# A change to a kernel

A Trainium2 kernel in raw Bass. Each change is traced through the code before it is run; then its result is given, and at the end why.

## The inputs

From the reference program:

~~~python
D_MODEL = 1024
BATCH = 1
SEQ = 512
DEPTH = 2
CHUNK = 64
Q_BLOCK = 128
N_HEADS = 4
HEAD_DIM = 128
BRANCH_W = N_HEADS * HEAD_DIM
RET_DK = HEAD_DIM
RET_DV = HEAD_DIM
GLA_DK = HEAD_DIM // 2
GLA_DV = HEAD_DIM
GLA_LOWRANK = 16
GLA_TAU = 16.0
FOX_D = HEAD_DIM
N_BRANCH = 3
D_FF = 2816
CONV_W = 3
ROPE_BASE = 10000.0
EPS = 1e-6
IN_SPLITS = (
    N_HEADS * RET_DK, N_HEADS * RET_DK, N_HEADS * RET_DV, N_HEADS * RET_DV,
    N_HEADS * GLA_DK, N_HEADS * GLA_DK, N_HEADS * GLA_DV, GLA_LOWRANK, N_HEADS * GLA_DV,
    N_HEADS * FOX_D, N_HEADS * FOX_D, N_HEADS * FOX_D, N_HEADS,
)
IN_W = sum(IN_SPLITS)
F32 = jnp.float32
N_MIXERS = 2
POOL_WINDOWS = (2, 4, 8, 16)
N_POOL_GROUPS = len(POOL_WINDOWS)
POOL_GROUP_DIM = D_MODEL // N_POOL_GROUPS
HEAD_DIM_2 = 64
N_HEADS_2 = D_MODEL // HEAD_DIM_2
D_ATTN = N_HEADS_2 * HEAD_DIM_2
ATTN_PATTERNS = ((128, 1), (512, 4), (2048, 16))
N_ATTN_GROUPS = len(ATTN_PATTERNS)
ROPE_THETA = 10000.0
NEG_INF = -1e30
def setup_inputs(seed=0):
    out = dict(first_inputs(seed))
    for name, value in second_inputs(seed + 1).items():
        if name != "x":
            out[name + "_2"] = value
    return out
def setup_inputs(seed=0):
    import zlib
    import numpy as np
    out = dict(_drawn_inputs(seed))
    spreads = {}
    factors = {'norm1_g': 4.917,
     'norm2_g': 5.738,
     'b_gla_a': 6.53,
     'b_fox_f': 6.911,
     'ret_norm_g': 8.0,
     'gla_norm_g': 8.0,
     'q_norm_g': 8.0,
     'k_norm_g': 8.0,
     'b_mg': 8.0,
     'b_conv': 8.0,
     'norm_mix_2': 8.0,
     'norm_ffn_2': 8.0,
     'pool_scale_2': 8.0,
     'attn_w_qkv_2': 3.392,
     'attn_w_out_2': 3.322}
    for name, (base, spread) in spreads.items():
        noise = np.random.default_rng([zlib.crc32(name.encode()), seed]).standard_normal(out[name].shape)
        drawn = base * np.exp(spread * noise) if base else spread * noise
        out[name] = jnp.asarray(drawn.astype(out[name].dtype))
    for name, factor in factors.items():
        out[name] = (out[name] * factor).astype(out[name].dtype)
    return out
~~~

## The kernel

This version passes the check below. Parts that the changes do not touch are left out, as marked.

~~~python
from contextlib import ExitStack
from itertools import chain
import concourse.bass as bass
import numpy as np
from concourse import mybir
F32 = mybir.dt.float32
F32R = mybir.dt.float32r
ALU = mybir.AluOpType
ACT = mybir.ActivationFunctionType
AXX = mybir.AxisListType.X
S = 512
D = 1024
# ... lines 13 to 104 left out
    def up(self, *keys):
        self.n += self.step
        for key in keys:
            key = key if isinstance(key, tuple) else (key,)
            if self.sure:
                assert self.table[key] == self.n, (self.sem, key)
            else:
                assert key not in self.table, key
            self.table[key] = self.n
        return self.sem, self.step
    def at(self, *key):
        if self.sure:
            return self.sem, self.table[key]
        return self.sem, 1
# ... lines 119 to 123 left out
    def wait_ge(self, *waits):
        for w in waits:
            if w is None:
                continue
            sem, value = w
            if self.met.get(id(sem), 0) < value:
                self.met[id(sem)] = value
                self.e.wait_ge(sem, value)
# ... lines 132 to 136 left out
class Marks:
    def __init__(self, sem):
        self.const = Mark(sem("const_set"))
        self.dense = Mark(sem("dense_product"))
        self.attn = Mark(sem("attention_product"))
# ... lines 142 to 146 left out
        self.aattn = Mark(sem("act_attention"))
        self.anorm = Mark(sem("act_norm"))
        self.vtake = Mark(sem("dve_evicted"))
        self.vattn = Mark(sem("dve_attention"))
# ... lines 151 to 170 left out
        self.I, self.T, self.out, self.m, self.raw, self.t, self.bank = I, T, out, marks, raw, t, bank
# ... lines 172 to 186 left out
        self.e, self.q, self.K, self.m, self.t, self.bank, self.I = e, Waits(e), K, K.m, K.t, K.bank, K.I
# ... lines 188 to 232 left out
    P.half_left = False
    for l in range(DEPTH):
        P.layer_begins(l)
        P.order = BIG4
# ... lines 237 to 239 left out
        P.order = ["b0", "b1"]
        weave(P.ret_attention(l), beside(P.fox_inputs(l), ada, 16))
        P.order = BIG3
# ... lines 243 to 249 left out
        P.order = BIG4
# ... lines 251 to 263 left out
        P.order = BIG3
    P.order = BIG4
# ... lines 266 to 276 left out
    P.order = BIG4
# ... lines 278 to 286 left out
class TensorSteps(Steps):
    def __init__(self, e, K):
        super().__init__(e, K)
        self.free = {b: None for b in K.bank}
# ... lines 291 to 327 left out
        self.free[b] = freed()
# ... lines 329 to 397 left out
    def head_rows(self, parts, ready, keys):
        e, q, ident = self.e, self.q, self.t["ident"]
        q.wait_ge(*ready, *[self.free[b] for b, _, _ in parts])
        for j in range(4):
            for b, r, row in parts:
                c = 32 * r + j
                r = slice(32 * r, 32 * r + 32)
                mm = e.matmul(self.bank[b][:, j * 128:j * 128 + 128], bc(ident[r, c:c + 1], 128), row[r, :], start=True,
                              stop=True)
        mm.then_inc(*self.m.stat.up(*keys))
    def spread(self, cols, b, ready, key, n=4):
        e, q = self.e, self.q
        q.wait_ge(ready, self.free[b])
        for r in range(n):
            mm = e.transpose(self.bank[b][:, r * 128:r * 128 + 128], bc(cols[:, r:r + 1], 128), self.t["ident"][:, :])
        mm.then_inc(*self.m.stat.up(key))
    def sums(self, nid, hf):
# ... lines 415 to 417 left out
        q.wait_ge(m.vnorm.at("ss", nid, 6, part_of(nid, 6, hf)), m.anorm.at("sq", nid, 7, part_of(nid, 7, hf)),
# ... lines 419 to 424 left out
        self.free[b] = m.anorm.at("sd", nid, hf)
# ... lines 426 to 436 left out
    def startup(self):
        e, q, m, t = self.e, self.q, self.m, self.t
        q.wait_ge(m.const.at("eps"))
        for j, n in ((4, 56), (0, 117), (1, 66), (2, 117), (3, 66)):
            b = ("s0", "s1")[j % 2]
            q.wait_ge(self.free[b], *[p.at(0) for p in m.par], m.con.at(0))
            e.transpose(self.bank[b][:, 0:n], t["PST"][0:n, j, :], t["ident"][0:n, 0:n]).then_inc(*m.stat.up(("par", j)))
# ... lines 444 to 449 left out
    def ada_row(self, i, b, gs=range(4)):
        e, q, m, t = self.e, self.q, self.m, self.t
        out = self.bank[b]
        q.wait_ge(m.anorm.at("ca"), self.free[b])
# ... lines 454 to 473 left out
        self.free[b] = m.vnorm.at("mod", 0, i)
    def first_sums(self):
        e, q, m, t = self.e, self.q, self.m, self.t
        st = self.bank["t1"]
        q.wait_ge(m.vnorm.at("ss", 0, 6, "w"), m.anorm.at("sq", 0, 7, "w"), self.free["t1"])
# ... lines 479 to 483 left out
        self.free["t1"] = m.anorm.at("sd", 0, 1)
# ... lines 485 to 533 left out
        self.free[b] = m.vnorm.at("mod", l, q_)
    def turn_x(self, ks):
        e, q, m, t = self.e, self.q, self.m, self.t
        for k in ks:
# ... lines 538 to 540 left out
            for r in range(4):
                mm = e.transpose(self.bank[b][:, r * 128:r * 128 + 128], t["XS"][:, r, k * 128:k * 128 + 128],
                                 t["ident"][:, :])
            mm.then_inc(*m.stat.up(("x", k)))
            self.free[b] = (m.vnorm if k % 2 else m.anorm).at("x", k)
# ... lines 546 to 558 left out
        e, q, m, t, bank, free = self.e, self.q, self.m, self.t, self.bank, self.free
# ... lines 560 to 594 left out
    def fox_inputs(self, l):
        m, t, bank = self.m, self.t, self.bank
# ... lines 597 to 603 left out
        for i in range(8):
            key = ("fq", l, i) if i < 4 else ("fk", l, i - 4)
# ... lines 606 to 622 left out
    def fox_norm(self, l):
        m, t = self.m, self.t
        for h in range(4):
            if h % 2 == 0:
# ... lines 627 to 632 left out
                for i in (h, 4 + h, 1 + h, 5 + h):
                    self.free[HEAD_BANKS[2 * (i % 2) + i // 4]] = m.vattn.at("fn", l, i)
            yield None
    def fox_attention(self, l):
        e, q, m, t, bank, free = self.e, self.q, self.m, self.t, self.bank, self.free
        steps = [(h, i) for h in range(4) for i in range(4)]
        def bias(h):
            q.wait_ge(m.vtake.at("cum", l), m.room.at("fbr", l), m.vnorm.at("bothR"), free["o"])
            e.matmul(bank["o"][:, :], bc(t["bothR"][64:128, h:h + 1], 128), t["FBR"][64:128, :], start=True,
                     stop=True).then_inc(*m.attn.up(("fc", l, h)))
            free["o"] = m.aattn.at("fc", l, h)
        def score(n):
            h, i = steps[n]
# ... lines 646 to 654 stand in the diff
            h, i = steps[n]
            b = f"t{n % 2}"
            q.wait_ge(m.vattn.at("fp", l, n), free[b])
            for j in range(i + 1):
                mm = e.transpose(bank[b][:, j * 128:j * 128 + 128], t["foxP"][:, n % 3, j * 128:j * 128 + 128],
                                 t["ident"][:, :])
            mm.then_inc(*m.attn.up(("ft", l, n)))
            free[b] = m.aattn.at("ft", l, n)
        def value(h):
            q.wait_ge(m.aattn.at("ft", l, 4 * h + 3), *[m.atake.at("fv", l, r) for r in range(4)],
# ... lines 665 to 691 left out
        e, q, m, t, bank, free = self.e, self.q, self.m, self.t, self.bank, self.free
# ... lines 693 to 704 left out
        e, q, m, t, bank, free = self.e, self.q, self.m, self.t, self.bank, self.free
# ... lines 706 to 902 left out
    def attn_inputs(self):
# ... lines 904 to 908 left out
        def turn_values():
            for p in turned:
                b = self.take_bank(("avr", p))
                q.wait_ge(m.atake.at("avt", p), self.free[b])
                for n in range(4):
                    c = slice(n * 128, n * 128 + 128)
                    mm = e.transpose(self.bank[b][:, c], t["aV"][:, c], t["ident"][:, :])
# ... lines 916 to 952 left out
        e, q, m, t, bank, free = self.e, self.q, self.m, self.t, self.bank, self.free
# ... lines 954 to 963 left out
    def attn_turn(self, s):
        e, q, m, t, bank, free = self.e, self.q, self.m, self.t, self.bank, self.free
# ... lines 966 to 968 left out
        for hh in range(2):
            for j in range(nt):
                c = 128 * (hh * nt + j)
                mm = e.transpose(bank[b][:, c:c + 128], t["aP"][:, s % 3, hh, j * 128:j * 128 + 128], t["ident"][:, :])
        mm.then_inc(*m.attn.up(("at", s)))
        free[b] = m.aattn.at("at", s)
    def attn_value(self, s):
        e, q, m, t, bank, free = self.e, self.q, self.m, self.t, self.bank, self.free
# ... lines 977 to 994 left out
    def attn_order(self):
        e, q, m, t, bank, free = self.e, self.q, self.m, self.t, self.bank, self.free
        V = t["aG"]
        q.wait_ge(m.vattn.at("msum", 0), free["t1"])
        for n in range(4):
            for r in range(4):
                mm = e.matmul(bank["t1"][32 * n:32 * n + 32, r:r + 5:4], t["ident"][:, r:128:4], V[:, n:n + 5:4],
# ... lines 1002 to 1005 left out
        m, free = self.m, self.free
# ... lines 1007 to 1011 left out
    def finish(self):
        e, q, m, t, bank, free = self.e, self.q, self.m, self.t, self.bank, self.free
        def turn(r, u):
# ... lines 1015 to 1017 left out
            for k in range(4 * u, 4 * u + 4):
                q.wait_ge(m.vnorm.at("y", 1) if r >= 2 and k == 7 else m.anorm.at("y", k, part_of(8, k, r // 2)))
                mm = e.transpose(bank[b][:, (k % 4) * 128:(k % 4) * 128 + 128], t["X"][:, k, r * 128:r * 128 + 128],
                                 t["ident"][:, :])
            mm.then_inc(*m.stat.up(("turned", i)))
            free[b] = m.anorm.at("row_out", i) if u else m.vnorm.at("row_out", i)
# ... lines 1024 to 1038 left out
class ScalarSteps(Steps):
# ... lines 1040 to 1043 left out
    def split(self, n):
        e, q, m, t, K = self.e, self.q, self.m, self.t, self.K
        while self.split_to <= n and self.split_to <= max(K.chunks, default=-1):
            c = self.split_to
            self.split_to += 1
            if c in K.chunks and K.chunks[c]["split"]:
                w = K.chunks[c]["width"]
                q.wait_ge(*K.loaded(c))
                e.activation(t["hi"][:, c % NSLOT, 0:w], K.raw[:, c % NSLOT, 0:w], ACT.Copy).then_inc(*m.hi.up(c))
# ... lines 1053 to 1100 left out
    def rstd(self, st, n, width, ready, out, key):
        self.q.wait_ge(ready)
        self.e.activation(out, st[:, 0:n], ACT.Sqrt, bias=self.t["eps"][:, 0:1], scale=1.0 / width).then_inc(*key)
    def square(self, nid, d, part, ready):
# ... lines 1105 to 1107 left out
        if d == 0:
            q.wait_ge(m.stat.at("sum", nid - 1, 1) if nid else None)
            e.activation(t["SS"][:, c], t["X"][:, 0, c], ACT.Square).then_inc(*m.anorm.up(("sq", nid, 0, part)))
# ... lines 1111 to 1113 left out
        e.activation(t["SQ"][:, d % 2, c], t["X"][:, d, c], ACT.Square).then_inc(*m.anorm.up(("sq", nid, d, part)))
# ... lines 1115 to 1119 left out
    def weigh(self, nid, d, part):
        t, c = self.t, cols_of(part)
        if nid == 8 and (d, part) != (7, 1):
            self.e.activation(t["X"][:, d, c], t["X"][:, d, c], ACT.Copy,
                              scale=t["PAR"][:, 544 + d:545 + d]).then_inc(*self.m.anorm.up(("y", d, part)))
    def x_norm(self, nid):
        e, q, m, t = self.e, self.q, self.m, self.t
        B = None if nid >= 4 else t["MOD"][:, nid // 2, 24 * (nid % 2):24 * (nid % 2) + 8]
        for hf in range(2):
            b = ("t1", "s1")[hf]
            c = halves_of(hf)
            self.rstd(self.bank[b], 2, D, m.stat.at("sum", nid, hf), t["RS"][:, 2 * hf:2 * hf + 2],
                      m.anorm.up(("sd", nid, hf)))
            yield None
            for k in range(KD):
                q.wait_ge(m.vnorm.at("nt", nid, hf, k))
                if B is None:
                    e.activation(t["HH"][:, k, c], t["NT"][:, k % 4, :], ACT.Copy).then_inc(*m.anorm.up(("hh", nid, hf, k)))
                else:
                    q.wait_ge(m.vnorm.at("mods", nid // 2, nid % 2))
                    e.activation(t["HH"][:, k, c], t["NT"][:, k % 4, :], ACT.Identity,
                                 bias=B[:, k:k + 1]).then_inc(*m.anorm.up(("hh", nid, hf, k)))
                if hf == 0 and k == 3:
                    yield None
            yield None
    def startup(self):
        e, q, m, t = self.e, self.q, self.m, self.t
        q.wait_ge(m.const.at("eps"))
        e.activation(t["RS"][:, 8:9], t["eps"][:, 0:1], ACT.Silu)
# ... lines 1149 to 1156 stand in the diff
            q.wait_ge(m.vnorm.at("nt", 0, 1, k))
            e.activation(t["HH"][:, k, :], t["NT"][:, 2 * (k % 2):2 * (k % 2) + 2, :].rearrange("p h c -> p (h c)"),
                         ACT.Identity, bias=t["MOD"][:, 0, k:k + 1]).then_inc(*m.anorm.up(("hh", 0, 1, k)))
    def prologue(self):
        m, t = self.m, self.t
        self.e.activation(t["RS"][:, 9:10], t["eps"][:, 0:1], ACT.Sqrt)
        self.turn_x(range(8))
        self.split(1)
        self.rstd(self.bank["t1"], 4, D, m.stat.at("sum", 0, 1), t["RS"][:, 0:4], m.anorm.up(("sd", 0, 0), ("sd", 0, 1)))
        self.split(2)
# ... lines 1167 to 1176 left out
    def turn_x(self, ks):
        e, q, m, t = self.e, self.q, self.m, self.t
        for k in ks:
            b = ("s0", "s1", "o", "t0")[k % 4]
            if k % 2 == 0:
                q.wait_ge(m.stat.at("x", k))
                e.activation(t["X"][:, k, :], self.bank[b][:, :], ACT.Copy).then_inc(*m.anorm.up(("x", k)))
            self.square(0, k, "w", (m.vnorm if k % 2 else m.anorm).at("x", k))
# ... lines 1185 to 1188 left out
    def rope(self, key, half, scale, tmp, kept, after=None):
# ... lines 1190 to 1192 left out
        for p in range(0, 128, 2 * half):
            for d, s in ((p, p + half), (p + half, p)):
                a = e.activation(tmp[d:d + half, :], out[s:s + half, :], ACT.Copy, scale=scale)
# ... lines 1196 to 1201 left out
    def ret_values(self, l):
        e, q, m, t = self.e, self.q, self.m, self.t
        def take(r):
# ... lines 1205 to 1208 left out
            e.activation(N, N, ACT.Copy, scale=-1.0 / 128).then_inc(*m.atake.up(("rvm", l, r)))
# ... lines 1210 to 1216 left out
        e, q, m, t, bank = self.e, self.q, self.m, self.t, self.bank
# ... lines 1218 to 1228 left out
    def fox_inputs(self, l):
# ... lines 1230 to 1236 left out
        e.activation(FFT[z, :], FFT[z, :], ACT.Exp, scale=-1.0).then_inc(*m.atake.up(("fexp", l)))
        q.wait_ge(m.atake.at("fexp", l))
        e.activation(FFT[z, :], FFT[z, :], ACT.Ln, bias=t["one"][z, 0:1]).then_inc(*m.atake.up(("fln", l)))
        for i in range(8):
            key = ("fq", l, i) if i < 4 else ("fk", l, i - 4)
# ... lines 1242 to 1247 left out
            if i == 2:
                q.wait_ge(m.vtake.at("scan", l), m.room.at("fbr", l))
                e.activation(t["FBR"][z, :], FFR[z, :], ACT.Copy, scale=-1.0).then_inc(*m.atake.up(("cumh", l)))
        def take(r):
            key = ("fv", l, r)
            q.wait_ge(m.dense.at(*key), m.stat.at("fsum", l, 1))
            e.activation(t["fv"][:, r, :], self.bank[self.K.where.get(key, "b0")][:, :],
                         ACT.Copy).then_inc(*m.atake.up(key))
# ... lines 1256 to 1262 left out
    def fox_attention(self, l):
        e, q, m, t, bank = self.e, self.q, self.m, self.t, self.bank
        P, PT = t["foxP"], t["foxT"]
        CB = [t["foxC0"], t["foxC1"]]
        steps = [(h, i) for h in range(4) for i in range(4)]
        def bias(h):
            q.wait_ge(m.attn.at("fc", l, h), m.vattn.at("fm", l, 4 * (h - 2) + 3) if h >= 2 else None)
            e.activation(CB[h % 2][:, :], bank["o"][:, :], ACT.Copy).then_inc(*m.aattn.up(("fc", l, h)))
# ... lines 1271 to 1275 left out
        def turned(n):
# ... lines 1277 to 1279 left out
            q.wait_ge(m.attn.at("ft", l, n), m.attn.at("fo", l, h - 2) if h >= 2 else None)
            e.activation(dst, bank[f"t{n % 2}"][:, 0:128 * (i + 1)].rearrange("p (j c) -> p j c", c=128),
                         ACT.Copy).then_inc(*m.aattn.up(("ft", l, n)))
        def value(h):
            q.wait_ge(m.attn.at("fo", l, h))
            e.activation(t["EfH"][:, h, :], bank["o"][:, :], ACT.Copy).then_inc(*m.aattn.up(("ef", l, h)))
# ... lines 1286 to 1297 left out
    def gla_inputs(self, l):
        e, q, m, t = self.e, self.q, self.m, self.t
        def keep_k(u):
            key = ("gk", l, u)
            q.wait_ge(m.dense.at(*key))
            e.activation(t["gk"][:, 2 * u:2 * u + 2, :],
                         self.bank[self.K.where.get(key, "b0")][:, :].rearrange("p (t c) -> p t c", t=2),
                         ACT.Copy).then_inc(*m.atake.up(key))
        def keep_v(r):
            key = ("gv", l, r)
            q.wait_ge(m.dense.at(*key))
            e.activation(t["gv"][:, r, :], self.bank[self.K.where.get(key, "b0")][:, :], ACT.Copy).then_inc(*m.atake.up(key))
        yield from self.project_rows(keep_k)
        yield from self.project_wide(keep_v)
        for c in range(2):
# ... lines 1313 to 1315 left out
            e.activation(t["gq"][:, c, :], self.bank[self.K.where.get(key, "b0")][:, :], ACT.Copy,
                         scale=64 ** -0.5).then_inc(*m.atake.up(key))
    def gla_attention(self, l):
        e, q, m, t, bank = self.e, self.q, self.m, self.t, self.bank
# ... lines 1320 to 1324 left out
        for u in range(2):
            q.wait_ge(m.aattn.at("gabs", l, u))
            e.activation(TA[:, u, :], TA[:, u, :], ACT.Exp, scale=-1.0).then_inc(*m.aattn.up(("gexp", l, u)))
# ... lines 1328 to 1332 left out
        for u in range(2):
            q.wait_ge(m.attn.at("gd", l, u))
            e.activation(ED[:, u, :], bank[f"t{u}"][:, :], ACT.Exp, scale=1.0 / 16).then_inc(*m.aattn.up(("gd", l, u)))
        q.wait_ge(m.attn.at("ga", l))
        e.activation(AD[:, 0:16], bank["s0"][:, 0:16], ACT.Exp, scale=1.0 / 16).then_inc(*m.aattn.up(("ga", l)))
# ... lines 1338 to 1353 left out
    def gated(self, l, which):
# ... lines 1355 to 1357 left out
        for h in range(4):
# ... lines 1359 to 1363 left out
            e.activation(EH[:, h, :], G[:, h, :], ACT.Copy).then_inc(*m.atake.up(("gateh", l, which, h)))
    def mixing(self, l, dp, branches):
# ... lines 1366 to 1380 left out
        for d in (2 * dp, 2 * dp + 1) if n == 1 else ():
            q.wait_ge(m.vtake.at("mixed", l, d, 1))
            e.activation(t["MH"][:, d, :], t["MX"][:, d % 2, :], ACT.Copy).then_inc(*m.atake.up(("mh", l, d)))
# ... lines 1384 to 1417 left out
    def ffn_jobs(self, i, j):
        e, q, m, t = self.e, self.q, self.m, self.t
        f, b = j // 2, j // 2 % 2
        CB, PAR = t["CB"], t["PAR"]
        if j % 2:
            q.wait_ge(m.vtake.at("gateup", i, f))
            e.activation(t["FH"][:, f, :], CB[:, b, :], ACT.Copy).then_inc(*m.atake.up(("fh", i, f)))
# ... lines 1425 to 1428 left out
        if i >= 2:
            e.activation(CB[:, b, :], out[:, :], ACT.Silu).then_inc(*m.atake.up(("silu", i, f)))
# ... lines 1431 to 1433 left out
        e.activation(CB[:, b, :], out[:, :], ACT.Identity, scale=PAR[:, w2:w2 + 1],
                     bias=PAR[:, bias:bias + 1]).then_inc(*m.atake.up(("tap", i, f)))
        q.wait_ge(m.vtake.at("conv", i, f))
        e.activation(CB[:, b, :], CB[:, b, :], ACT.Silu).then_inc(*m.atake.up(("silu", i, f)))
    def ffn_up(self, i):
        yield from self.projects(range(2 * KF), (1, 3, 5, 7)[i], lambda j: self.ffn_jobs(i, j))
    def pool_mixer(self):
        e, q, m, t = self.e, self.q, self.m, self.t
        def high(d):
            q.wait_ge(m.vtake.at("mean", d))
            e.activation(t["PH"][:, d, :], self.bank[POOL_BANKS[d % 2]][:, :], ACT.Copy).then_inc(*m.atake.up(("ph", d)))
        def scaled(d):
            q.wait_ge(m.dense.at("z", d))
            e.activation(t["ZH"][:, d, :], self.bank[self.K.where.get(("z", d), "b0")][:, :], ACT.Copy,
                         scale=t["PAR"][:, 552 + d:553 + d]).then_inc(*m.atake.up(("z", d)))
        def take(j):
# ... lines 1450 to 1454 left out
            e.activation(t["U"][:, d % 2, 16:16 + S], self.bank[self.K.where.get(key, "b0")][:, :],
                         ACT.Copy).then_inc(*m.atake.up(key))
# ... lines 1457 to 1476 left out
    def attn_inputs(self):
# ... lines 1478 to 1484 left out
        def keep_rows(u):
            key = ("av", 0, u)
            q.wait_ge(m.dense.at(*key))
            e.activation(t["av"][:, 2 * u:2 * u + 2, 0:256],
                         self.bank[self.K.where.get(key, "b0")][:, :].rearrange("p (t c) -> p t c", t=2),
                         ACT.Copy).then_inc(*m.atake.up(key))
        def keep_tile(p):
            out = self.bank[self.K.where.get(("avt", p), "b0")]
            q.wait_ge(m.dense.at("avt", p), m.attn.at("avr", p - 1) if p > 2 else None)
            if p < 3:
                a = e.activation(t["aV"][:, :], out[:, :], ACT.Copy)
            else:
                a = e.activation(t["aV"][:, :].rearrange("p (r l) -> p r l", r=4),
                                 out[:, :].rearrange("p (l r) -> p r l", r=4), ACT.Copy)
            a.then_inc(*m.atake.up(("avt", p)))
        def turn_values():
            for p in turned:
                q.wait_ge(m.attn.at("avr", p))
                e.activation(t["av"][:, :, p * 128:p * 128 + 128],
                             self.bank[self.K.where.get(("avr", p), "b0")][:, :].rearrange("p (t c) -> p t c", t=4),
                             ACT.Copy).then_inc(*m.atake.up(("av", p, 0)))
# ... lines 1506 to 1541 left out
    def attn_heads(self):
        e, q, m, t, bank = self.e, self.q, self.m, self.t, self.bank
        def exp(s):
# ... lines 1545 to 1547 left out
            for hh in range(2):
                c = 4 * (2 * p + hh) + n
                P = t["aP"][:, s % 3, hh, 0:w]
                a = e.activation(P, P, ACT.Exp, scale=-1.0, bias=t["aM"][:, c:c + 1], accum_out=t["aDEN"][:, c:c + 1])
            a.then_inc(*m.aattn.up(("ae", s)))
        def turned(s):
# ... lines 1554 to 1556 left out
            e.activation(t["aPT"][:, c:c + w], bank[f"t{s % 2}"][:, 0:w], ACT.Copy).then_inc(*m.aattn.up(("at", s)))
        def value(s):
            p, n = PAIRS[s]
            if n == 3:
                q.wait_ge(m.attn.at("ao", s))
                e.activation(t["MO"][:, p, :], bank["o"][:, :],
                             ACT.Copy).then_inc(*m.aattn.up(("mo", p)))
# ... lines 1564 to 1581 left out
    def attn_merge(self):
        e, q, m, t = self.e, self.q, self.m, self.t
        for p in range(8):
            q.wait_ge(m.vattn.at("mo", p))
            e.activation(t["YH"][:, p, :], t["aT"][:, p % 2, :], ACT.Copy).then_inc(*m.aattn.up(("yh", p)))
    def finish(self):
        e, q, m, t, bank = self.e, self.q, self.m, self.t, self.bank
        def store(r):
            i = 2 * r + 1
            q.wait_ge(m.stat.at("turned", i), m.vnorm.at("r", 8, r // 2))
            e.activation(t["OT"][:, r, 512:1024], bank[TURN_BANKS[r][1]][:, :], ACT.Copy,
                         scale=t["RS"][:, r:r + 1]).then_inc(*m.anorm.up(("row_out", i)))
# ... lines 1594 to 1607 left out
class VectorSteps(Steps):
# ... lines 1609 to 1647 left out
    def x_update(self, nid, d, part, gate):
# ... lines 1649 to 1653 left out
        if gate is None:
            a = e.tensor_tensor(X[:, d, c], out[:, c], X[:, d, c], ALU.add)
        else:
            a = e.scalar_tensor_tensor(out=X[:, d, c], in0=out[:, c], scalar=gate[:, d:d + 1], in1=X[:, d, c],
                                       op0=ALU.mult, op1=ALU.add)
        a.then_inc(*m.vnorm.up(("x", nid, d, part)))
        self.add_late(nid, d, part)
    def add_late(self, nid, d, part):
        e, q, m, t = self.e, self.q, self.m, self.t
        if self.late is not None:
            dd, pp, before = self.late
            c = cols_of(pp)
            q.wait_ge(m.anorm.at("sq", nid, dd, pp), before)
            e.tensor_tensor(t["SS"][:, c], t["SS"][:, c], t["SQ"][:, dd % 2, c], ALU.add).then_inc(
# ... lines 1668 to 1670 left out
        if d == 0:
            self.summed = m.anorm.at("sq", nid, 0, part)
        elif d < KD - 1:
            self.late = (d, part, self.summed)
    def x_norm(self, nid):
        e, q, m, t = self.e, self.q, self.m, self.t
        X, HH, HL, NT, PAR = t["X"], t["HH"], t["HL"], t["NT"], t["PAR"]
# ... lines 1678 to 1681 left out
        for hf in range(2):
            RS = t["RS"][:, 2 * hf:2 * hf + 2]
            q.wait_ge(m.anorm.at("sd", nid, hf))
# ... lines 1685 to 1688 left out
            for k in range(KD + 1):
# ... lines 1690 to 1694 left out
                if k:
                    j = k - 1
                    q.wait_ge(m.anorm.at("hh", nid, hf, j))
                    if B is None:
                        a = e.tensor_tensor(HL[:, j, c], NT[:, j % 4, :], HH[:, j, c].bitcast(F32), ALU.subtract)
                    else:
                        a = e.scalar_tensor_tensor(out=HL[:, j, c], in0=NT[:, j % 4, :], scalar=B[:, j:j + 1],
                                                   in1=HH[:, j, c].bitcast(F32), op0=ALU.add, op1=ALU.subtract)
# ... lines 1703 to 1706 left out
    def startup(self):
# ... lines 1708 to 1714 left out
        e.tensor_tensor(t["bothR"][:, :], t["ident"][:, 96:100], t["ident"][:, 64:68], ALU.add).then_inc(
            *m.vnorm.up(("bothR",)))
    def ada_add(self, l, q_):
# ... lines 1718 to 1721 left out
        e.tensor_tensor(t["MOD"][:, l, a:z], self.out_of(("col", l, q_))[:, 0:z - a], t["PAR"][:, c + a:c + z],
                        ALU.add).then_inc(*m.vnorm.up(*[("mod", l, r) for r in rows]))
    def first_mods(self, i):
# ... lines 1725 to 1729 left out
        e.tensor_tensor(pairs(t["MOD"][:, 0, 0:16])[:, :, two], pairs(self.out_of(("col", 0, i))[:, 0:4]),
                        pairs(t["PAR"][:, c:c + 16])[:, :, two], ALU.add).then_inc(*m.vnorm.up(("mod", 0, i)))
        q.wait_ge(m.vnorm.at("mod", 0, i))
        e.scalar_tensor_tensor(out=t["NA"][:, 0, two], in0=t["MOD"][:, 0, 8 + 2 * i:10 + 2 * i], scalar=1.0,
                               in1=t["PAR"][:, g:g + 2], op0=ALU.add, op1=ALU.mult).then_inc(
# ... lines 1735 to 1740 left out
    def prologue(self):
# ... lines 1742 to 1745 left out
        q.wait_ge(m.anorm.at("sd", 0, 1))
        e.reciprocal(t["RS"][:, 0:4], t["RS"][:, 0:4]).then_inc(*m.vnorm.up(("r", 0, 0), ("r", 0, 1)))
        self.first_low(2)
    def first_low(self, n):
# ... lines 1750 to 1752 left out
        e.tensor_tensor(t["lo"][:, n, 0:1024], self.K.raw[:, n, 0:1024], t["hi"][:, n, 0:1024].bitcast(F32),
                        ALU.subtract).then_inc(*m.vnorm.up(("lo", n)))
    def first_tiles(self):
# ... lines 1756 to 1764 left out
        def low(k):
            q.wait_ge(m.anorm.at("hh", 0, 1, k))
            e.scalar_tensor_tensor(out=t["HL"][:, k, :], in0=NT[k % 2], scalar=B[:, k:k + 1],
                                   in1=HH[:, k, :].bitcast(F32), op0=ALU.add, op1=ALU.subtract).then_inc(
# ... lines 1769 to 1776 left out
    def ada(self, l, q_):
        e, q, m, t = self.e, self.q, self.m, self.t
        AA, CA = t["AA"], t["CA"]
        for g in range(4):
# ... lines 1781 to 1784 left out
            for k in range(2):
                kk = 2 * g + k
                done = [("ada", l, q_, kk)] + ([("chunk", n)] if k and g < 3 else [])
                if kk == 0:
                    q.wait_ge(m.anorm.at("ca"), m.stat.at("col", 0, 3) if (l, q_) == (0, 4) else
                              m.vnorm.at("ada", *((l, q_ - 1) if q_ else (l - 1, 11)), "s"))
                    a = e.tensor_scalar(AA[:, :], raw[:, 0:512], CA[:, 0:1], None, ALU.mult)
                else:
                    q.wait_ge(m.vnorm.at("ada", l, q_, kk - 1))
                    a = e.scalar_tensor_tensor(out=AA[:, :], in0=raw[:, k * 512:k * 512 + 512], scalar=CA[:, kk:kk + 1],
                                               in1=AA[:, :], op0=ALU.mult, op1=ALU.add)
# ... lines 1796 to 1810 left out
    def ada_sums(self, l, q_, n, room):
# ... lines 1812 to 1817 left out
        e.tensor_reduce(t["AS"][:, 16 * i:16 * i + 16], room.rearrange("p (b i) -> p b i", i=32), AXX, ALU.add).then_inc(
# ... lines 1819 to 1827 left out
    def mods(self, l, which):
# ... lines 1829 to 1832 left out
        e.scalar_tensor_tensor(out=t["NA"][:, 2 * l + which, :], in0=t["MOD"][:, l, s + 8:s + 16], scalar=1.0,
                               in1=t["PAR"][:, c:c + 8], op0=ALU.add, op1=ALU.mult).then_inc(
# ... lines 1835 to 1837 left out
    def rope(self, key, dst, scale, tmp, cos, sin):
        self.rope_cos(key, dst, scale, cos, self.m.cos.at(key[1]), self.m.atake.at(*key))
        self.rope_sin(key, dst, dst, tmp, tmp, sin, self.m.sin.at(key[1]))
    def rope_cos(self, key, dst, scale, cos, table, more):
        self.q.wait_ge(self.m.dense.at(*key), table, more)
        self.e.scalar_tensor_tensor(out=dst, in0=self.out_of(key)[:, :], scalar=scale, in1=cos, op0=ALU.mult,
                                    op1=ALU.mult).then_inc(*self.m.vtake.up(("cosine", *key)))
    def rope_sin(self, key, dst, src, tmp, swapped, sin, table):
# ... lines 1846 to 1849 left out
        e.tensor_tensor(dst, src, swapped, ALU.add).then_inc(*m.vtake.up(key))
# ... lines 1851 to 1857 left out
    def ret_values(self, l):
        e, q, m, t = self.e, self.q, self.m, self.t
        def take(r):
# ... lines 1861 to 1863 left out
            e.tensor_reduce(N, self.out_of(key)[:, :].rearrange("p (n c) -> p n c", c=128), AXX,
                            ALU.add).then_inc(*m.vtake.up(("rvs", l, r)))
        yield from self.project_wide(take)
    def ret_attention(self, l):
        e, q, m, t, bank = self.e, self.q, self.m, self.t, self.bank
# ... lines 1869 to 1892 left out
    def fox_inputs(self, l):
# ... lines 1894 to 1901 left out
        e.tensor_scalar(FFR[z, :], out[z, :], t["BF"][z, l:l + 1], None, ALU.add).then_inc(*m.vtake.up(("small", l)))
        for i in range(8):
            key = ("fq", l, i) if i < 4 else ("fk", l, i - 4)
# ... lines 1905 to 1909 left out
            if i == 1:
                q.wait_ge(m.atake.at("fln", l), m.vtake.at("small", l))
                e.scalar_tensor_tensor(out=FFT[z, :], in0=FFR[z, :], scalar=0.0, in1=FFT[z, :], op0=ALU.min,
                                       op1=ALU.subtract).then_inc(*m.vtake.up(("logf", l)))
                q.wait_ge(m.vtake.at("logf", l))
                e.tensor_tensor_scan(FFR[z, :], bc(one, S), FFT[z, :], 0.0, ALU.mult, ALU.add).then_inc(
                    *m.vtake.up(("scan", l)))
            if i == 3:
                q.wait_ge(m.atake.at("cumh", l), m.room.at("fbr", l))
                e.scalar_tensor_tensor(out=t["FBR"][64:68, :], in0=FFR[z, :], scalar=-1.0,
                                       in1=t["FBR"][z, :].bitcast(F32), op0=ALU.mult, op1=ALU.subtract).then_inc(
# ... lines 1921 to 1923 left out
    def fox_roots(self, l, k):
        R = self.t["foxR"][:, k, :]
        self.q.wait_ge(self.m.aattn.at("fsd", l, k))
        self.e.reciprocal(R, R).then_inc(*self.m.vattn.up(("fr", l, k)))
    def fox_norm(self, l):
        e, q, m, t, bank = self.e, self.q, self.m, self.t, self.bank
        PAR, GQ = t["PAR"], t["GQ"]
        cq, ck = pcol(l, "q_norm_g"), pcol(l, "k_norm_g")
        e.tensor_scalar(GQ[:, 0:1], PAR[:, cq:cq + 1], 128 ** -0.5, None, ALU.mult).then_inc(*m.vattn.up(("gq", l)))
        for h in range(4):
            for i, dst, col in ((h, t["fq"], GQ[:, 0:1]), (4 + h, t["fk"], PAR[:, ck:ck + 1])):
                b = HEAD_BANKS[2 * (h % 2) + i // 4]
                q.wait_ge(m.stat.at("fspread", l, i), m.vattn.at("gq", l), m.vtake.at(("fq", "fk")[i // 4], l, h))
                e.scalar_tensor_tensor(out=dst[:, h, :], in0=dst[:, h, :], scalar=col, in1=bank[b][:, :], op0=ALU.mult,
                                       op1=ALU.mult).then_inc(*m.vattn.up(("fn", l, i)))
            yield None
    def fox_attention(self, l):
        e, q, m, t, bank = self.e, self.q, self.m, self.t, self.bank
        P, M, R = t["foxP"], t["foxM"], t["foxD"]
        CB = [t["foxC0"], t["foxC1"]]
        steps = [(h, i) for h in range(4) for i in range(4)]
# ... lines 1945 to 1955 stand in the diff
            e.reciprocal(R[:, n:n + 1], R[:, n:n + 1]).then_inc(*m.vattn.up(("frec", l, n)))
            q.wait_ge(m.vattn.at("frec", l, n))
            e.tensor_scalar(P[:, n % 3, 0:w], P[:, n % 3, 0:w], R[:, n:n + 1], None, ALU.mult).then_inc(
                *m.vattn.up(("fp", l, n)))
        def value(h):
# ... lines 1961 to 1969 stand in the diff
                value((n - 6) // 4)
            yield None
    def gla_inputs(self, l):
        yield from self.project_rows(lambda u: None)
        yield from self.project_wide(lambda r: None)
        for c in range(2):
            yield from self.tile()
    def gla_attention(self, l):
        e, q, m, t, bank = self.e, self.q, self.m, self.t, self.bank
        LA, TA, ED, AD, SA, GO = t["LA"], t["TA"], t["ED"], t["AD"], t["SA"], t["GO"]
        yield None
        for u in range(2):
            q.wait_ge(m.aattn.at("gln", l, u))
            e.scalar_tensor_tensor(out=LA[:, u, :], in0=bank[f"s{u}"][:, :], scalar=0.0, in1=TA[:, u, :], op0=ALU.min,
                                   op1=ALU.subtract).then_inc(*m.vattn.up(("la", l, u)))
# ... lines 1985 to 1993 left out
        for p2 in range(2):
            q.wait_ge(m.attn.at("gkv", l, p2), m.aattn.at("ga", l))
            for n in range(8):
                for hh in range(2):
# ... lines 1998 to 2002 left out
                    else:
                        q.wait_ge(m.vattn.at("gs", l, p2, n - 1, hh))
                        a = e.scalar_tensor_tensor(out=SA[r, p2, n, :], in0=SA[r, p2, n - 1, :],
                                                   scalar=AD[r, p2 * 8 + n:p2 * 8 + n + 1], in1=kv, op0=ALU.mult,
                                                   op1=ALU.add)
# ... lines 2008 to 2026 left out
    def gated(self, l, which):
# ... lines 2028 to 2030 left out
        for h in range(4):
# ... lines 2032 to 2035 left out
            e.tensor_tensor(EL[:, h, :], G[:, h, :], EH[:, h, :].bitcast(F32), ALU.subtract).then_inc(
                *m.vtake.up(("gated", l, which, h)))
    def mixing(self, l, dp, branches):
        e, q, m, t = self.e, self.q, self.m, self.t
        SG, MX = t["SG"], t["MX"]
        for n in branches:
# ... lines 2042 to 2044 left out
            for u in range(2):
# ... lines 2046 to 2053 left out
                else:
                    e.tensor_tensor(SG[:, u, :], out[:, :], SG[:, u, :], ALU.mult).then_inc(*m.vtake.up(("br", l, d, n)))
                    q.wait_ge(m.vtake.at("br", l, d, n))
                    e.tensor_tensor(MX[:, u, :], MX[:, u, :], SG[:, u, :], ALU.add).then_inc(
                        *m.vtake.up(("mixed", l, d, n)))
        for d in (2 * dp, 2 * dp + 1) if n == 1 else ():
            q.wait_ge(m.atake.at("mh", l, d))
            e.tensor_tensor(t["ML"][:, d, :], MX[:, d % 2, :], t["MH"][:, d, :].bitcast(F32), ALU.subtract).then_inc(
# ... lines 2062 to 2096 left out
    def ffn_jobs(self, i, j):
        e, q, m, t = self.e, self.q, self.m, self.t
        f, b = j // 2, j // 2 % 2
        CB = t["CB"]
        if j % 2:
            key = ("gateup", i, f)
            q.wait_ge(m.dense.at(*key), m.atake.at("silu", i, f))
            e.tensor_tensor(CB[:, b, :], CB[:, b, :], self.out_of(key)[:, :], ALU.mult).then_inc(*m.vtake.up(key))
            q.wait_ge(m.atake.at("fh", i, f))
            e.tensor_tensor(t["FL"][:, f, :], CB[:, b, :], t["FH"][:, f, :].bitcast(F32), ALU.subtract).then_inc(
                *m.vtake.up(("ff", i, f)))
        elif i < 2:
# ... lines 2109 to 2112 left out
            e.scalar_tensor_tensor(out=CB[:, b, 1:S], in0=out[:, 0:S - 1], scalar=tap(1), in1=CB[:, b, 1:S],
                                   op0=ALU.mult, op1=ALU.add).then_inc(*m.vtake.up(("conv1", i, f)))
            q.wait_ge(m.vtake.at("conv1", i, f))
            e.scalar_tensor_tensor(out=CB[:, b, 2:S], in0=out[:, 0:S - 2], scalar=tap(0), in1=CB[:, b, 2:S],
                                   op0=ALU.mult, op1=ALU.add).then_inc(*m.vtake.up(("conv", i, f)))
    def ffn_up(self, i):
        yield from self.projects(range(2 * KF), (1, 3, 5, 7)[i], lambda j: self.ffn_jobs(i, j))
    def pool_mixer(self):
        e, q, m, t = self.e, self.q, self.m, self.t
        e.memset(t["U"][:, :, 0:16], 0.0).then_inc(*m.vtake.up(("none",)))
        def low(d):
            q.wait_ge(m.atake.at("ph", d))
            e.tensor_tensor(t["PL"][:, d, :], self.bank[POOL_BANKS[d % 2]][:, :], t["PH"][:, d, :].bitcast(F32),
                            ALU.subtract).then_inc(*m.vtake.up(("p", d)))
        def scaled(d):
            q.wait_ge(m.atake.at("z", d))
            e.scalar_tensor_tensor(out=t["ZL"][:, d, :], in0=self.out_of(("z", d))[:, :],
                                   scalar=t["PAR"][:, 552 + d:553 + d], in1=t["ZH"][:, d, :].bitcast(F32),
                                   op0=ALU.mult, op1=ALU.subtract).then_inc(*m.vtake.up(("z", d)))
        def take(j):
# ... lines 2133 to 2138 left out
            q.wait_ge(m.atake.at("pool", d), m.vtake.at("none"),
                      m.vtake.at("p", POOL_IN[j - 2]) if j >= 2 else m.anorm.at("sd", 4, 1))
            e.tensor_tensor_scan(W[:, :], self.out_of(("pool", d))[:, :], U[:, 16 - w:16 - w + S], 0.0, ALU.add,
                                 ALU.subtract).then_inc(*m.vtake.up(("sum", d)))
# ... lines 2143 to 2146 left out
            e.scalar_tensor_tensor(out=W[:, :], in0=W[:, :], scalar=1.0 / w, in1=U[:, 16:16 + S], op0=ALU.mult,
                                   op1=ALU.subtract).then_inc(*m.vtake.up(("mean", d)))
# ... lines 2149 to 2202 left out
    def attn_heads(self):
        e, q, m, t, bank = self.e, self.q, self.m, self.t, self.bank
        M, DEN, R = (t[x] for x in ("aM", "aDEN", "aR"))
# ... lines 2206 to 2208 left out
        def top(s):
# ... lines 2210 to 2212 left out
            for hh in range(2):
                k = 4 * (2 * p + hh) + n
                a = e.tensor_tensor_reduce(t["aP"][:, s % 3, hh, 0:w], bank[f"s{hh}"][:, 0:w],
                                           attn_mask(t, 2 * p + hh, n), 1.0, 3e38, ALU.add, ALU.min, M[:, k:k + 1])
            a.then_inc(*m.vattn.up(("am", s)))
        def scale(s):
# ... lines 2219 to 2223 left out
            for hh in range(2):
                k = 4 * (2 * p + hh) + n
                P = t["aP"][:, s % 3, hh, 0:w]
                a = e.tensor_scalar(P, P, R[:, k:k + 1], None, ALU.mult)
            a.then_inc(*m.vattn.up(("ap", s)))
        for i in range(ATTN_STEPS):
# ... lines 2230 to 2234 left out
            if 1 <= i < 33:
                scale(i - 1)
# ... lines 2237 to 2248 left out
    def lse_top(self, g):
        e, q, m, t = self.e, self.q, self.m, self.t
        V, M, LT = t["aG"], t["aM"], t["aLT"]
# ... lines 2252 to 2254 left out
        e.tensor_reduce(V[:, 8 * g:8 * g + 4], self.lse_view(M, g), AXX, ALU.min).then_inc(*m.vattn.up(("mtop", g)))
        q.wait_ge(m.vattn.at("mtop", g))
        top = V[:, 8 * g:8 * g + 4].unsqueeze(2).to_broadcast([128, 4, h1 - h0])
        e.tensor_tensor(self.lse_view(LT, g), top, self.lse_view(M, g), ALU.subtract).then_inc(*m.vattn.up(("mdiff", g)))
    def lse_sum(self, g):
        e, q, m, t = self.e, self.q, self.m, self.t
        V, DEN, LT = t["aG"], t["aDEN"], t["aLT"]
# ... lines 2262 to 2267 left out
        e.tensor_reduce(V[:, 8 * g + 4:8 * g + 8], self.lse_view(LT, g), AXX, ALU.add).then_inc(*m.vattn.up(("msum", g)))
    def group_views(self):
        W, V = self.t["aL"], self.t["aG"]
# ... lines 2271 to 2273 left out
    def group_tops(self):
# ... lines 2275 to 2279 left out
        e.tensor_tensor(share, W.unsqueeze(1).to_broadcast([128, 3, 4]), tops, ALU.subtract).then_inc(
            *m.vattn.up(("mgap",)))
    def group_shares(self):
# ... lines 2283 to 2287 left out
        e.tensor_reduce(W, share.rearrange("p g n -> p n g"), AXX, ALU.add).then_inc(*m.vattn.up(("mtot",)))
# ... lines 2289 to 2291 left out
        e.tensor_tensor(share, share, W.unsqueeze(1).to_broadcast([128, 3, 4]), ALU.mult).then_inc(
            *m.vattn.up(("mal",)))
    def attn_merge(self):
        e, q, m, t, bank = self.e, self.q, self.m, self.t, self.bank
# ... lines 2296 to 2298 left out
        for p in range(9):
# ... lines 2300 to 2307 left out
            if p:
                q.wait_ge(m.aattn.at("yh", p - 1))
                e.tensor_tensor(t["YL"][:, p - 1, :], F[:, (p - 1) % 2, :], t["YH"][:, p - 1, :].bitcast(F32),
                                ALU.subtract).then_inc(*m.vattn.up(("y", p - 1)))
    def finish(self):
        e, q, m, t, bank = self.e, self.q, self.m, self.t, self.bank
# ... lines 2314 to 2318 left out
        def root(hf):
            RS = t["RS"][:, 2 * hf:2 * hf + 2]
            q.wait_ge(m.anorm.at("sd", 8, hf))
# ... lines 2322 to 2328 left out
        q.wait_ge(m.anorm.at("sq", 8, 7, 1))
# ... lines 2330 to 2336 left out
def pool_program(e, K):
# ... lines 2338 to 2340 left out
    for n, chunk in sorted(K.chunks.items()):
# ... lines 2342 to 2345 left out
        e.tensor_tensor(t["lo"][:, s, 0:w], K.raw[:, s, 0:w], t["hi"][:, s, 0:w].bitcast(F32), ALU.subtract).then_inc(
# ... lines 2347 to 2354 left out
def sync_program(e, K):
# ... lines 2356 to 2358 left out
        before = n - NSLOT
# ... lines 2360 to 2406 left out
    for r in range(4):
        q.wait_ge(m.vnorm.at("row_out", 2 * r), m.anorm.at("row_out", 2 * r + 1))
        e.dma_start(K.out[0, r * 128:r * 128 + 128, :], t["OT"][:, r, :]).then_inc(*m.stored[r].up(0))
    q.wait_ge(*[s.at(0) for s in m.stored])
def places(nc):
    with ExitStack() as ctx:
# ... lines 2413 to 2415 left out
        at = [base]
        t = {}
        def fixed(name, shape, dt=F32):
            n = int(np.prod(shape[1:])) * 4
            t[name] = nc.alloc_sbuf_tensor_at(name, shape, dt, offset=at[0])
            at[0] += (n + 31) // 32 * 32
        fixed("X", [128, 8, S])
        t["OT"] = nc.alloc_sbuf_tensor_at("OT", [128, 4, D], F32, offset=at[0])
        fixed("HH", [128, 8, S], F32R)
        fixed("HL", [128, 8, S], F32R)
        raw = nc.alloc_sbuf_tensor_at("raw", [128, NSLOT, 1024], F32, offset=at[0])
        fixed("lo", [128, NSLOT, 1024], F32R)
        fixed("hi", [128, NSLOT, 1024], F32R)
        fixed("CON", [128, CON_W])
        c = 0
        for name, n in CON:
            t[name] = t["CON"][:, c:c + n]
            c += n
        t["causal"] = t["window"][:, 128:256]
        for name, n in (("PAR", 640), ("ones", 2), ("eps", 2),
                        ("CA", 8), ("RS", 16), ("GQ", 2), ("BF", 2), ("foxM", 16), ("foxD", 16),
# ... lines 2437 to 2444 stand in the diff
        fixed("NA", [128, 4, 8])
        fixed("aG", [128, 24])
        fixed("AA", [128, S])
        fixed("AS", [128, 64])
        big = (at[0] + 127) // 128 * 128
        assert big + 49 * TB <= nc.sbuf_usable_end, big + 49 * TB - nc.sbuf_usable_end
        def area(name, tile, shape, dt=F32):
            t[name] = nc.alloc_sbuf_tensor_at(name, shape, dt, offset=big + int(tile * TB))
            assert big + int(tile * TB) + int(np.prod(shape[1:])) * 4 <= big + 49 * TB, name
        area("SQ", 44, [128, 2, S])
# ... lines 2455 to 2462 left out
        area("fq", 12, [128, 4, S])
        area("fk", 16, [128, 4, S])
# ... lines 2465 to 2473 left out
        area("retS", 28, [128, 4, S])
        area("fqS", 16, [128, 4, S])
        area("fkS", 20, [128, 4, S])
        area("foxR", 32, [128, 2, 128])
        area("retR", 34, [128, 128])
        area("GLR", 46, [128, S])
        area("FBR", 46, [128, S], F32R)
        area("FFR", 47, [128, S])
        area("FFT", 48, [128, S])
        area("foxP", 36, [128, 3, S])
# ... lines 2484 to 2489 stand in the diff
        area("SA", 36, [128, 2, 8, 128])
        area("GO", 20, [128, 4, S])
        area("ErH", 12, [128, 4, S], F32R)
        area("ErL", 16, [128, 4, S], F32R)
        area("EgH", 0, [128, 4, S], F32R)
        area("EgL", 4, [128, 4, S], F32R)
        area("LA", 36, [128, 2, S])
        area("TA", 38, [128, 2, S])
        area("ED", 41, [128, 2, S])
# ... lines 2499 to 2507 left out
        area("CB", 44, [128, 2, S])
# ... lines 2509 to 2526 left out
        bank = {b: ctx.enter_context(nc.psum_tensor(b, [128, S], F32))
                for b in ("b0", "b1", "b2", "s0", "s1", "t0", "t1", "o")}
        return ctx.pop_all(), t, raw, bank
def build(nc, I, T, out):
    stack, t, raw, bank = places(nc)
# ... lines 2532 to 2585 left out
~~~

## The check

Each version is built for the chip and then run in the instruction-level simulator with its race detector on. The run must end, and the outputs must be finite and agree with the reference within bounds. A version can fail by a data race, a semaphore race, a deadlock, NaN or inf, wrong values, a read of memory that it has not written, or a refusal by the build. The simulator fills memory that was never written with NaN and refuses most reads of bytes that still belong to an earlier tile.

## Change 1, to the kernel above

~~~diff
--- before.py
+++ after.py
@@ -646,9 +646,8 @@
             b = f"s{n % 2}"
             w = 128 * (i + 1)
             o = bank[b]
-            q.wait_ge(m.vattn.at("fn", l, h), m.vattn.at("fn", l, 4 + h), free[b], m.anorm.at("causalR"))
-            e.matmul(o[:, 0:w], t["fq"][:, h, i * 128:w], t["fk"][:, h, 0:w], start=True, stop=False)
-            e.matmul(o[:, i * 128:w], t["identR"][:, :], t["causalR"][:, :], start=False,
+            q.wait_ge(m.vattn.at("fn", l, h), m.vattn.at("fn", l, 4 + h), free[b])
+            e.matmul(o[:, 0:w], t["fq"][:, h, i * 128:w], t["fk"][:, h, 0:w], start=True,
                      stop=True).then_inc(*m.attn.up(("fs", l, n)))
             free[b] = m.vattn.at("fm", l, n)
         def turn(n):
@@ -1149,8 +1148,6 @@
         q.wait_ge(m.vnorm.at("par", 4))
         e.activation(t["CA"][:, :], t["PAR"][:, 512 + 48:512 + 56], ACT.Silu).then_inc(*m.anorm.up(("ca",)))
         q.wait_ge(m.con.at(0))
-        e.activation(t["identR"][:, :], t["ident"], ACT.Copy).then_inc(*m.anorm.up(("identR",)))
-        e.activation(t["causalR"][:, :], t["causal"], ACT.Copy, scale=-1.0).then_inc(*m.anorm.up(("causalR",)))
     def high(self, ks):
         e, q, m, t = self.e, self.q, self.m, self.t
         for k in ks:
@@ -1945,11 +1942,25 @@
         def top(n):
             h, i = steps[n]
             w = 128 * (i + 1)
-            q.wait_ge(m.attn.at("fs", l, n), m.aattn.at("fc", l, h), m.attn.at("ft", l, n - 3) if n >= 3 else None)
-            e.tensor_tensor_reduce(P[:, n % 3, 0:w], bank[f"s{n % 2}"][:, 0:w], CB[h % 2][:, 0:w], 1.0, -3e38, ALU.add,
-                                   ALU.max, M[:, n:n + 1]).then_inc(*m.vattn.up(("fm", l, n)))
+            d = w - 128
+            q.wait_ge(m.attn.at("fs", l, n), m.vattn.at("fcm", l, h), m.attn.at("ft", l, n - 3) if n >= 3 else None)
+            if i:
+                e.tensor_tensor_reduce(P[:, n % 3, 0:d], bank[f"s{n % 2}"][:, 0:d], CB[h % 2][:, 0:d], 1.0, -3e38, ALU.add,
+                                       ALU.max, t["foxM2"][:, n:n + 1]).then_inc(*m.vattn.up(("fmo", l, n)))
+            e.tensor_tensor_reduce(P[:, n % 3, d:w], bank[f"s{n % 2}"][:, d:w], t["foxCM"][:, h % 2, d:w], 1.0, -3e38,
+                                   ALU.add, ALU.max, M[:, n:n + 1]).then_inc(*m.vattn.up(("fm", l, n)))
             q.wait_ge(m.vattn.at("fm", l, n))
+            if i:
+                e.tensor_tensor(M[:, n:n + 1], M[:, n:n + 1], t["foxM2"][:, n:n + 1], ALU.max).then_inc(
+                    *m.vattn.up(("fmax", l, n)))
+                q.wait_ge(m.vattn.at("fmax", l, n))
             e.tensor_scalar(M[:, n:n + 1], M[:, n:n + 1], -1.0, None, ALU.mult).then_inc(*m.vattn.up(("fneg", l, n)))
+        def masked(h):
+            q.wait_ge(m.aattn.at("fc", l, h))
+            e.tensor_tensor(t["foxCM"][:, h % 2, :].rearrange("p (b c) -> p b c", b=4),
+                            CB[h % 2][:, :].rearrange("p (b c) -> p b c", b=4),
+                            t["causal"].unsqueeze(1).to_broadcast([128, 4, 128]), ALU.subtract).then_inc(
+                *m.vattn.up(("fcm", l, h)))
         def scale(n):
             w = 128 * (steps[n][1] + 1)
             q.wait_ge(m.aattn.at("fe", l, n))
@@ -1961,9 +1972,12 @@
             q.wait_ge(m.aattn.at("ef", l, h))
             e.tensor_tensor(t["EfL"][:, h, :], bank["o"][:, :], t["EfH"][:, h, :].bitcast(F32), ALU.subtract).then_inc(
                 *m.vattn.up(("ef", l, h)))
+        masked(0)
         for n in range(19):
             if n < 16:
                 top(n)
+            if n in (1, 8, 12):
+                masked((n + 3) // 4 if n > 1 else 1)
             if 1 <= n <= 16:
                 scale(n - 1)
             if n >= 6 and n % 4 == 2:
@@ -2437,8 +2451,7 @@
                         ("AD", 16), ("RVM", 16), ("aM", 64), ("aLT", 64), ("aDEN", 64), ("aR", 64), ("aL", 16)):
             fixed(name, [128, n])
         fixed("WA", [128, 256])
-        fixed("identR", [128, 128], F32R)
-        fixed("causalR", [128, 128], F32R)
+        fixed("foxM2", [128, 16])
         fixed("bothR", [128, 4], F32R)
         t["one"] = t["ones"]
         fixed("MOD", [128, 2, 48])
@@ -2484,6 +2497,7 @@
         area("foxT", 39, [128, 7 * S])
         area("foxC0", 31, [128, S])
         area("foxC1", 35, [128, S])
+        area("foxCM", 8, [128, 2, S])
         area("gk", 0, [128, 4, 256])
         area("gv", 2, [128, 4, S])
         area("gq", 6, [128, 2, S])
~~~

### Trace

1. The hunks, in diff order.
- `score(n)` on TensorE drops the wait on `causalR` and the identity matmul. One matmul from `fq`, `fk` into `s0`/`s1` now has `start=True, stop=True`.
- ScalarE `startup` drops the copies that made `identR` and `causalR`.
- VectorE `top(n)` splits the reduce into columns 0:d and d:w, adds `foxM2`, `foxCM`, and the marks `fmo`, `fmax`, `fcm`. A new `masked(h)` writes `foxCM[:, h % 2, :]`.
- The VectorE loop calls `masked(0)` first, then `masked` when `n in (1, 8, 12)`, after `top(n)`.
- `places` replaces the two [128, 128] buffers by `foxM2` [128, 16] and adds `foxCM` at tile 8, shape [128, 2, S].

2. The matmul. For n=0, (h, i) = (0, 0), w=128: it writes columns 0:128 of `s0`. For n=7, (1, 3), w=512: the whole of `s1`. A start-and-stop matmul overwrites all of its output, so no partial sum is left open. The wait on `free[b]`, set to `fm` of step n-2, stays. Is that wait enough now that two VectorE reads touch the bank? `fmo` is issued before `fm` and both read the bank. The mark waited for is on the second, and the Trainium skill describes VectorE as a strict FIFO queue, with DRAIN after each op. The later `fm` value also lies above `fmo` on the one semaphore `vattn`, so a wait for it counts both increments. That closes it.

3. Removed names. Does something still use `identR` or `causalR`? The printed uses are the removed ones. Other uses would have to be in left-out lines, so nothing is decided from them. The `q.wait_ge(m.con.at(0))` that preceded the copies remains. `bothR` is separate and keeps its own line.

4. Arithmetic of the mask. The old code made `causalR` as `causal` times -1.0 and added it into PSUM through an identity. The new code forms `CB - causal` per 128-column block. `t["causal"].unsqueeze(1).to_broadcast([128, 4, 128])` repeats the mask for all four blocks, and `top` takes block i through d:w, with d = 128i. For i=2, w=384 and d=256, giving columns 256:384, the diagonal block. The added value is the same sum in another grouping. Off-diagonal columns 0:256 use the plain `CB`. The values agree.

5. The two maxima. For i=0 the `if i:` branch is skipped and `M[:, n]` comes from the diagonal reduce alone. For n=3, with i=3, `foxM2[:, 3]` is written with `fmo`, `M[:, 3]` with `fm`. Then `q.wait_ge(m.vattn.at("fm", l, n))` precedes the `tensor_tensor` max, which reads both. `fm` is above `fmo`, so both producers are waited for. `fmax` is waited for before the negation. `foxM2` column 0 of each head is never written, but it is also never read. Every operand is SBUF or a single PSUM input, legal for VectorE.

6. Does the ScalarE rewrite of `CB` outrun `masked`? `bias(h)` for h=2 waits `fm` of step 4*(2-2)+3 = 3. `masked(0)` is issued before `top(0)`, and `top(0)` waits its `fcm`, so the read of `foxC0` is complete by then. Steps 0 to 3 read `foxC0` in their off-diagonal parts and their `fm` follows. No gap here.

7. Placement of `foxCM`. Tiles 8 and 9, while `gq` at 6 with [128, 2, 256 or more] is printed as [128, 2, S] and ends at 8, `EgL` at 4 ends at 8, and `fq` begins at 12. Other areas over 8 and 9 are in left-out lines; this cannot be settled. The fixed space falls: two buffers of 512 bytes go, 64 bytes come.

8. Where is each `fcm` produced relative to the `top` that waits for it? `steps` is `[(h, i) for h in range(4) for i in range(4)]`, so the first step of head h is n=4h.
- Before the loop: `masked(0)`. `top(0)` to `top(3)` wait `fcm` of head 0, already issued.
- n=1: `top(1)`, then `masked(1)`. Its first user is `top(4)`, issued three trips later. It needs ScalarE's `fc` of head 1, which `bias(1)` issues with no wait on `fm`, as `if h >= 2` shows.
- n=8: the body runs `top(n)` first because `n < 16`. `steps[8]` is (2, 0). `top(8)` emits `q.wait_ge(m.attn.at("fs", l, n), m.vattn.at("fcm", l, h), ...)` with h=2. The call `masked((8 + 3) // 4)`, that is `masked(2)`, comes after `top(8)` in the same trip.
- n=12: `steps[12]` is (3, 0), and `masked(15 // 4)` = `masked(3)` again follows `top(12)`.

9. Could the wait for `fcm` of head 2 be met or skipped otherwise? `Waits.wait_ge` emits a wait when `self.met.get(id(sem), 0) < value`. The value is `self.table[key]`, recorded by `up`, which adds `step` per increment in VectorE issue order and asserts in the sure pass that the number matches. `fcm` of head 2 is issued after `fm`, `fneg` of step 8 and so has a value above everything that VectorE has increased before `top(8)`. An earlier wait in the printed code on `vattn` reaches at most marks of step 7 or its scale, so `met` does not cover it. The wait is emitted on VectorE's queue, for a value that only VectorE's own later instructions bring.

10. Could another engine raise `vattn`? Its marks in the printed code are all on VectorE instructions: `fm`, `fneg`, `fr`, `fn`, `fp`, `frec`, `ef`. Is the unsure pass a way out? There `at` returns value 1, but that pass only fills the table; the sure pass uses real numbers. Since the queue does not pass over a wait, `masked(2)` never starts. TensorE and ScalarE then stall as well.

11. Anything that would be met earlier? A second write to `foxCM[:, 0]` would happen only in `masked(2)`, beyond the stop. Steps 0 to 7 read initialised data: `foxCM` slot 0 from `masked(0)` and slot 1 from `masked(1)`, both waited through `fcm`. `P[:, n % 3]` keeps its wait for `ft` of step n-3, ahead of both partial writes.

12. Weighing. The placement of `foxCM` is undecided, and only a possible fault. The self-wait at `top(8)` is certain on every schedule, in layer 0 already: VectorE waits for an increment behind it in its own program. The forecast is a hang, found by the simulator stopping.

Verdict before the run: it deadlocks (chance of passing: 3 in 100).

### Result

The version deadlocked.

~~~text
DeadlockException: Deadlock detected!
simulate(): machine quiescent with 41 timeline(s) still parked — deadlock:
  core 0 I-17127: parked on SemWait { wait: SyncWait { sync_type: semaphore, id: 111, ant_name: Some("dve_attention"), wait_mode: sem_ge_imm, wait_value: Some(84), wait_reg: None }, receive_overhead_ns: 7 }
  core 0 I-20671: parked on SemWait { wait: SyncWait { sync_type: semaphore, id: 111, ant_name: Some("dve_attention"), wait_mode: sem_ge_imm, wait_value: Some(83), wait_reg: None }, receive_overhead_ns: 8 }
[cut]
~~~

## Trying a fix

Step 8 of the trace found this fault: `top(8)` waits for `fcm` of head 2, which `masked(2)` brings only later in trip 8. The semaphore `dve_attention` is `vattn`; of the parked waits for 84 and 83, 84 is likely `fcm` and 83 `fneg` of step 8. `masked(3)` after `top(12)` repeats the slip.

~~~diff
--- before.py
+++ after.py
@@ -1975,8 +1975,8 @@
         masked(0)
         for n in range(19):
+            if n in (4, 8, 12):
+                masked(n // 4)
             if n < 16:
                 top(n)
-            if n in (1, 8, 12):
-                masked((n + 3) // 4 if n > 1 else 1)
             if 1 <= n <= 16:
                 scale(n - 1)
~~~

Each `masked(h)` now stands directly before `top(4 * h)`, where the kernel before the change waited for the same `fc`, so no new circular wait arises. The slot of `foxCM` being rewritten was last read by `top(4 * h - 5)`, whose `fm` VectorE has waited for. `bias(3)` still follows `fm` of step 7, which follows `masked(1)`. The main risk is a tensor in left-out lines that shares tiles 8 and 9 with `foxCM`. Chance of passing: 77 in 100.

The patched version passed the check.

The pass confirms the patch and the cause; the patched version was not run on a chip. It cures the fault and keeps the whole change. It gives up the early `masked(1)`, moved from trip 1 to trip 4. The forecast's "last read by `top(4 * h - 5)`" holds for h=2 and 3; for h=1 it names step -1, and layer 0 has no earlier reader.

## Why change 1 failed

The deciding rule comes from the code: an engine that runs its program in order cannot meet a wait whose count needs an increment standing behind that wait, and no other printed instruction raises `fcm`. The skill's PSUM page adds that VectorE's queue is strict FIFO, so a chip would hang too (not run). Before the change `top(n)` waited for ScalarE's `fc`, which another engine brings.

The trace in hindsight. The forecast was right. Step 8 decided it by setting `masked(2)` after `top(8)`, and step 9 showed that the wait is really emitted.

One detail is false. Step 6 says "Steps 0 to 3 read `foxC0` in their off-diagonal parts"; step 0 has i=0 and no such part, so steps 1 to 3 do. Step 9 allows waits up to "marks of step 7 or its scale", which is loose: `scale(7)` comes after `top(8)` in trip 8, so the last printed wait on `vattn` before it is for `frec` of step 6. Step 10's list of the printed marks on `vattn` is also incomplete: `gq`, `la`, `am`, `ap` and the change's own `fmo`, `fmax` and `fcm` are among those missing, though all of them are on VectorE instructions. None of this changes the finding.

Steps 3 and 7 left other users of the removed names and the tiles under `foxCM` to left-out lines. The patched version leaves both as the change made them. Its pass settles the names, since the build would stop at a name that `places` no longer makes, and it settles the tiles for the simulator only.

To carry over. When one in-order engine both raises and awaits a mark inside a loop, list for each trip the position of the producing call against the first consuming call, especially at the trips where the head index changes.
